# A change to a kernel

A Trainium2 kernel in Tile. Each change is traced through the code before it is run; then its result is given, and at the end why.

## The inputs

From the reference program:

~~~python
D_MODEL = 1024
BATCH = 1
SEQ = 1024
DEPTH = 1
A_WIDTH = 256
A_GROUPS = 4
A_GDIM = A_WIDTH // A_GROUPS
CHUNK = 128
B_WIDTH = 256
POOL_WINDOWS = (2, 4, 8, 16)
B_GROUPS = len(POOL_WINDOWS)
B_GDIM = B_WIDTH // B_GROUPS
C_HEADS = 4
C_HEAD_DIM = 64
C_VDIM = 2 * C_HEAD_DIM
C_QK_WIDTH = C_HEADS * 2 * C_HEAD_DIM
C_V_WIDTH = C_HEADS * C_VDIM
Q_BLOCK = 128
N_BUCKETS = 32
MAX_EXACT = 16
MAX_DISTANCE = 128
IN_COLS = 2 * A_WIDTH + B_WIDTH + 2 * C_QK_WIDTH + C_V_WIDTH
N_BRANCH = 3
D_FF = 2816
CONV_WIDTH = 3
EPS = 1e-6
kernel_name = 'hybrid_gated_parallel_block'
_drawn_inputs = setup_inputs
def setup_inputs(seed: int = 0) -> dict:
    key = jax.random.key(seed)
    ks = jax.random.split(key, 24)
    L, D = DEPTH, D_MODEL
    def nrm(k, shape, scale):
        return jax.random.normal(k, shape, jnp.float32) * scale
    def gain(k, shape):
        return 1.0 + nrm(k, shape, 0.05)
    return {
        'x': nrm(ks[0], (BATCH, SEQ, D), 1.0),
        'attn_norm_g': gain(ks[1], (L, D)),
        'w_in': nrm(ks[2], (L, D, IN_COLS), D ** -0.5),
        'w_gate': nrm(ks[3], (L, D, N_BRANCH * D), D ** -0.5),
        'b_gate': nrm(ks[4], (L, N_BRANCH * D), 0.01),
        'sgu_ln_g': gain(ks[5], (L, A_WIDTH)),
        'sgu_ln_b': nrm(ks[6], (L, A_WIDTH), 0.01),
        'sgu_w': nrm(ks[7], (L, A_GROUPS, CHUNK, CHUNK), CHUNK ** -0.5),
        'sgu_b': gain(ks[8], (L, A_GROUPS, CHUNK)),
        'proj_a': nrm(ks[9], (L, A_WIDTH, D), A_WIDTH ** -0.5),
        'pool_w': nrm(ks[10], (L, B_GROUPS, B_GDIM, B_GDIM), B_GDIM ** -0.5),
        'pool_scale': gain(ks[11], (L, B_WIDTH)),
        'proj_b': nrm(ks[12], (L, B_WIDTH, D), B_WIDTH ** -0.5),
        'diff_lam': nrm(ks[13], (L, 4, C_HEAD_DIM), 0.1),
        'diff_subln_g': gain(ks[14], (L, C_VDIM)),
        'proj_c': nrm(ks[15], (L, C_V_WIDTH, D), C_V_WIDTH ** -0.5),
        'w_out': nrm(ks[16], (L, D, D), D ** -0.5),
        'ffn_norm_g': gain(ks[17], (L, D)),
        'w_up': nrm(ks[18], (L, D, 2 * D_FF), D ** -0.5),
        'conv_w': nrm(ks[19], (L, CONV_WIDTH, D_FF), CONV_WIDTH ** -0.5),
        'conv_b': nrm(ks[20], (L, D_FF), 0.01),
        'w_down': nrm(ks[21], (L, D_FF, D), D_FF ** -0.5),
        'rel_bias': nrm(ks[22], (N_BUCKETS, C_HEADS), 0.5),
        'final_norm_g': gain(ks[23], (D,)),
    }
def setup_inputs(seed=0):
    import zlib
    import numpy as np
    out = dict(_drawn_inputs(seed))
    spreads = {}
    factors = {'b_gate': 8.0,
     'sgu_ln_g': 4.987,
     'sgu_ln_b': 59.285,
     'sgu_b': 3.891,
     'pool_scale': 2.778,
     'diff_lam': 8.0,
     'diff_subln_g': 2.968,
     'conv_b': 24.651,
     'ffn_norm_g': 3.481}
    for name, (base, spread) in spreads.items():
        noise = np.random.default_rng([zlib.crc32(name.encode()), seed]).standard_normal(out[name].shape)
        drawn = base * np.exp(spread * noise) if base else spread * noise
        out[name] = jnp.asarray(drawn.astype(out[name].dtype))
    for name, factor in factors.items():
        out[name] = (out[name] * factor).astype(out[name].dtype)
    return out
~~~

## The kernel

This version passes the check below. Parts that the changes do not touch are left out, as marked.

~~~python
import math
from contextlib import ExitStack
import numpy as np
import concourse.bass as bass
import concourse.tile as tile
from concourse import mybir
from concourse.masks import make_identity
from concourse._compat import with_exitstack
F32 = mybir.dt.float32
I32 = mybir.dt.int32
F32R = mybir.dt.float32r
AF = mybir.ActivationFunctionType
ALU = mybir.AluOpType
AX = mybir.AxisListType
P = 128
D = 1024
S = 1024
KT = D // P
NH = 512
DFF = 2816
FT = DFF // P
NHEAD = 4
NREL = 1151
PASSES = ((0, 0), (0, 1), (1, 0))
C_GA, C_GF, C_GO = 0, 8, 16
C_BG = 24
C_CB = C_BG + 24
C_CW = C_CB + FT
C_PS = C_CW + 3 * FT
C_SG = C_PS + 2
C_IW = C_SG + 1
C_CI = C_IW + 2
C_END = C_CI + 32
W_LG, W_LB = 0, 256
W_BS = 512
W_LAM = W_BS + 256
W_END = W_LAM + 256
# ... lines 38 to 57 left out
):
    nc = tc.nc
    PSUM = bass.MemoryType.PSUM
    const = ctx.enter_context(tc.tile_pool(name="const", bufs=1))
    sm = ctx.enter_context(tc.tile_pool(name="sm", bufs=2))
    cp = ctx.enter_context(tc.tile_pool(name="cp", bufs=6))
    wp = ctx.enter_context(tc.tile_pool(name="wp", bufs=13))
    ap_ = ctx.enter_context(tc.tile_pool(name="ap", bufs=34))
    dram = ctx.enter_context(tc.tile_pool(name="dram", bufs=1, space=bass.MemoryType.DRAM))
    cnt = [0]
    def nm(s):
        cnt[0] += 1
        return f"{s}_{cnt[0]}"
    def a4(shape=None, dt=F32, n="a"):
        return ap_.tile(shape or [P, S], dt, tag="a", name=nm(n))
    def w4(shape=None, dt=F32, n="w"):
        return wp.tile(shape or [P, S], dt, tag="w", name=nm(n))
    def c2(n="c", dt=F32):
        return cp.tile([P, NH], dt, tag="c", name=nm(n))
    def tiny(n, tag, bufs=4):
        return sm.tile([P, n], F32, tag=tag, name=nm(tag), bufs=bufs)
    def split(hi, lo, src, eng=None):
        nc.scalar.copy(hi, src)
        (eng or nc.vector).tensor_tensor(out=lo, in0=src, in1=hi.bitcast(F32), op=ALU.subtract)
    def half(j):
        return slice(j * NH, (j + 1) * NH)
    def accumulate(dst, src):
        nc.gpsimd.dma_start(out=dst, in_=src, accum_op=ALU.add)
    cs = const.tile([P, C_END], F32, name="cs")
    nc.sync.dma_start(out=cs, in_=cpk)
    ident = const.tile([P, P], F32, name="ident")
    make_identity(nc, ident)
    ones = const.tile([P, P], F32, name="ones")
    nc.vector.memset(ones, 1.0)
    RB = const.tile([P, S], F32, name="RB")
    def col(c):
        return cs[:, c:c + 1]
    def rsqrt(a, n, act=True):
# ... lines 96 to 99 left out
        else:
            nc.vector.tensor_scalar(out=y.bitcast(I32), in0=a.bitcast(I32), scalar1=-0.5, scalar2=float(0x5f3759df),
                                    op0=ALU.mult, op1=ALU.add)
        for _ in range(1 if act else 3):
            nc.vector.scalar_tensor_tensor(out=t, in0=y, scalar=-0.5, in1=y, op0=ALU.mult, op1=ALU.mult)
            nc.vector.tensor_tensor(out=t, in0=t, in1=a, op=ALU.mult)
            nc.vector.scalar_tensor_tensor(out=y, in0=t, scalar=1.5, in1=y, op0=ALU.add, op1=ALU.mult)
        return y
    def ss_cols(ps, sq, nt, nk, k):
        for t in range(nt):
            c = t * nk + k
            nc.tensor.matmul(ps[:, c:c + 1], lhsT=sq[:, t * P:(t + 1) * P], rhs=ones[:, 0:1],
                             start=True, stop=True)
    def bcast_rows(rs, nt, dst, pool):
        for g in range(0, nt, 4):
            pb = pool()
            for j in range(4):
                nc.tensor.matmul(pb[:, j * P:(j + 1) * P], lhsT=rs[:, g + j:g + j + 1].broadcast_to([P, P]),
                                 rhs=ident, start=True, stop=True)
            nc.scalar.copy(dst[:, g * P:(g + 4) * P], pb)
    def rms4(sq, hs, pool):
        rms4b(rms4a(sq, pool), hs, pool)
    def rms4a(sq, pool):
        ps = pool()
        ss_cols(ps, sq, 4, 1, 0)
        t = tiny(4, "ssum")
        nc.vector.tensor_scalar(out=t, in0=ps[:, :4], scalar1=1.0 / D, scalar2=1e-6, op0=ALU.mult, op1=ALU.add)
        return rsqrt(t, 4)
    def rms4b(r, hs, pool):
        bcast_rows(r, 4, RB[:, hs], pool)
    def add_sq(acc, blk, alloc):
        if acc is None:
            acc = alloc()
            nc.scalar.activation(out=acc, in_=blk, func=AF.Square)
            return acc
        sq = c2("sq")
        nc.scalar.activation(out=sq, in_=blk, func=AF.Square)
        accumulate(acc, sq)
        return acc
    def op1(src, n="op", eng=None):
        t = a4([P, 2, NH], F32R, n)
        split(t[:, 0, :], t[:, 1, :], src, eng)
        return t[:, 0, :], t[:, 1, :]
    def op2(src, alloc, n="op"):
        h, l = alloc([P, 2, NH], F32R, n + "h"), alloc([P, 2, NH], F32R, n + "l")
        split(h, l, src.rearrange("p (a b) -> p a b", a=2))
        return [(h[:, j, :], l[:, j, :]) for j in range(2)]
    def mm3(ps, w, x, first, last, more=False):
        for i, (a, b) in enumerate(PASSES):
            nc.tensor.matmul(ps, lhsT=w[a], rhs=x[b], start=first and i == 0, stop=last and i == 2,
                             skip_group_check=more)
    def wsl(w, j, n=P):
        return w[0][:, j * n:(j + 1) * n], w[1][:, j * n:(j + 1) * n]
    class Act:
        def __init__(self):
            self.b = [[None, None] for _ in range(KT)]
            self.T = [{} for _ in range(4)]
        def winograd(self, xt, j, T4=True):
            t, u = xt[j], xt[j + 4]
            b11, b12, b21, b22 = t[:, :NH], t[:, NH:], u[:, :NH], u[:, NH:]
            e = nc.vector
            e.tensor_tensor(out=b11, in0=b12, in1=b11, op=ALU.subtract)
            e.tensor_tensor(out=b12, in0=b22, in1=b12, op=ALU.subtract)
            e.tensor_tensor(out=b22, in0=b22, in1=b11, op=ALU.subtract)
            t1, t3 = op2(t, a4, "T")
            if T4:
                e.tensor_tensor(out=b21, in0=b21, in1=b22, op=ALU.subtract)
                t4, t2 = op2(u, a4, "T")
                self.T[j].update(T4=t4)
            else:
                t2 = op1(b22, "T2")
            self.T[j].update(T1=t1, T2=t2, T3=t3)
        def block(self, kt, j):
            if (kt // 4, j) != (0, 1):
                self.T[kt % 4]["B%d%d" % (kt // 4 + 1, j + 1)] = self.b[kt][j]
    def prepare(src, eng=nc.gpsimd):
        r1, r2 = w4(n="r1"), w4(n="r2")
        nc.sync.dma_start(out=r1, in_=src[0])
        nc.sync.dma_start(out=r2, in_=src[1])
        a11, a12, a22, a21 = r1[:, :NH], r1[:, NH:], r2[:, :NH], r2[:, NH:]
        s1, s2 = w4(n="s1"), w4(n="s2")
        sub = ALU.subtract
        eng.tensor_tensor(out=s1[:, :NH], in0=a21, in1=a22, op=ALU.add)
        eng.tensor_tensor(out=s1[:, NH:], in0=s1[:, :NH], in1=a11, op=sub)
        eng.tensor_tensor(out=s2[:, :NH], in0=a11, in1=a21, op=sub)
        eng.tensor_tensor(out=s2[:, NH:], in0=a12, in1=s1[:, NH:], op=sub)
        A11, A12 = op2(r1, w4, "A")
        S1, S2 = op2(s1, w4, "S")
        t = w4([P, 2, NH], F32R, "A22")
        split(t[:, 0, :], t[:, 1, :], a22)
        A22 = (t[:, 0, :], t[:, 1, :])
        S3, S4 = op2(s2, w4, "S")
        return A11, A12, A22, S1, S2, S3, S4
    def load_w(src):
        raw = w4(n="wr")
        nc.sync.dma_start(out=raw, in_=src)
        hi, lo = w4(dt=F32R, n="wh"), w4(dt=F32R, n="wl")
        split(hi, lo, raw)
        return hi, lo
    def strassen_pair(src, h, alloc_ps, mid=lambda: None):
        A11, A12, A22, S1, S2, S3, S4 = prepare(src) if isinstance(src, bass.AP) else src
        def prod(ps, w, tn, first, more):
            for j in range(4):
                mm3(ps, wsl(w, j), h.T[j][tn], first and j == 0, j == 3, more)
        def add(o, ps, c):
            nc.vector.tensor_tensor(out=o, in0=ps, in1=c, op=ALU.add)
        b1 = alloc_ps()
        prod(b1, A11, "B11", True, True)
        c_1 = c2()
        nc.scalar.copy(c_1, b1)
        b3 = alloc_ps()
        prod(b3, S1, "T1", True, True)
        prod(b1, S2, "T2", False, True)
        c_2 = c2()
        nc.scalar.copy(c_2, b1)
        mid()
        F1 = a4(n="F1")
        b2 = alloc_ps()
        prod(b2, A12, "B21", True, False)
        add(F1[:, :NH], b2, c_1)
        mid()
        prod(b1, S3, "T3", False, True)
        c_3 = c2()
        nc.scalar.copy(c_3, b1)
        F2 = a4(n="F2")
        add(F2[:, NH:], b3, c_3)
        mid()
        b4 = alloc_ps()
        prod(b4, A22, "T4", True, False)
        add(F2[:, :NH], b4, c_3)
        mid()
        prod(b3, S4, "B22", False, True)
        add(F1[:, NH:], b3, c_2)
        return F1, F2
    st1 = ExitStack()
    p1 = st1.enter_context(tc.tile_pool(name="p1", bufs=6, space=PSUM, reuse_waits="tile"))
    def pb1():
        return p1.tile([P, NH], F32, tag="b", name=nm("b"), bufs=6)
    def pm1():
        return p1.tile([P, NH], F32, tag="m", name=nm("m"), bufs=2)
    xt = [a4(n="x") for _ in range(KT)]
    h = Act()
    R8 = const.tile([P, 8], F32, name="R8")
    warm = tiny(1, "warm", 1)
    nc.scalar.activation(out=warm, in_=ones[:, 0:1], func=AF.Sqrt)
    def load_x(kt, j):
        i = nc.sync.dma_start(out=xt[kt][:, half(j)], in_=xT[kt, :, half(j)])
        if j == 1 and kt == 0:
            tc.keep_in_program_order(i)
    def scaled(kt, j):
        src = xt[kt][:, half(j)]
        t = a4([P, 2, NH], F32R, "hb")
        nc.scalar.mul(t[:, 0, :], src, col(C_GA + kt))
        nc.vector.scalar_tensor_tensor(out=t[:, 1, :], in0=src, scalar=col(C_GA + kt), in1=t[:, 0, :].bitcast(F32),
                                       op0=ALU.mult, op1=ALU.subtract)
        h.b[kt][j] = t[:, 0, :], t[:, 1, :]
        h.block(kt, j)
    acc = {}
    def squares(kt, j):
        k = 2 * j + kt % 2
        src = xt[kt][:, half(j)]
        sq = c2("acc" if kt < 2 else "sq")
        nc.scalar.activation(out=sq, in_=src, func=AF.Square)
        if kt < 2:
            acc[k] = sq
        else:
            nc.vector.tensor_tensor(out=acc[k], in0=acc[k], in1=sq, op=ALU.add)
    def factors(j):
        with tc.high_priority():
            nc.vector.tensor_tensor(out=acc[2 * j], in0=acc[2 * j], in1=acc[2 * j + 1], op=ALU.add)
            ps = pm1()
            ss_cols(ps, acc[2 * j], 4, 1, 0)
            t = tiny(4, "ssum")
            nc.vector.tensor_scalar(out=t, in0=ps[:, :4], scalar1=1.0 / D, scalar2=1e-6, op0=ALU.mult, op1=ALU.add)
            nc.vector.tensor_copy(R8[:, 4 * j:4 * j + 4], rsqrt(t, 4, j == 0))
    def gain(kt):
        nc.scalar.mul(xt[kt], xt[kt], col(C_GA + kt))
    def times_r(F, eng=None):
        (eng or nc.gpsimd).tensor_tensor(out=F, in0=F, in1=RB, op=ALU.mult)
    def load_parts(src, n, small=False):
        raw = None if small else a4(n="wr")
        hi, lo = w4(dt=F32R, n="wh"), w4(dt=F32R, n="wl")
        for k in range(n):
            sl = slice(k * S // n, (k + 1) * S // n)
            r = c2("wr") if small else raw[:, sl]
            nc.sync.dma_start(out=r, in_=src[:, sl])
            split(hi[:, sl], lo[:, sl], r)
            yield hi, lo
    pw = pm1()
    for _ in range(10):
        nc.tensor.matmul(pw[:, :P], lhsT=ones, rhs=ones, start=True, stop=True)
    gens = [load_parts(w_fm[i].rearrange("p a b -> p (a b)"), 4) for i in range(2)]
    load_x(0, 0)
    w_u = [next(g) for g in gens]
    load_x(1, 0)
    uT = [a4(n="uT") for _ in range(2)]
    vg = [a4([P, 4, 256], n="vg") for _ in range(2)]
    rb = const.tile([33, NHEAD], F32, name="rb")
    nc.sync.dma_start(out=rb, in_=rbx)
    frow = dram.tile([NHEAD, NREL], F32, name="frow")
    fsc = dram.tile([NHEAD, P, NREL], F32, name="fsc")
    def rel_bias():
        for c0 in range(0, NREL, NH):
            n = min(NH, NREL - c0)
            oh, fb = c2("oh"), c2("fb")
            nc.sync.dma_start(out=oh[:33, :n], in_=oneh[:, c0:c0 + n])
            pf = pm1()
            nc.tensor.matmul(pf[:NHEAD, :n], lhsT=rb, rhs=oh[:33, :n], start=True, stop=True)
            nc.scalar.mul(fb[:NHEAD, :n], pf[:NHEAD, :n], -1.0)
            nc.sync.dma_start(out=frow[:, c0:c0 + n], in_=fb[:NHEAD, :n])
        for hd in range(NHEAD):
            nc.sync.dma_start(out=fsc[hd], in_=frow[hd:hd + 1, :].broadcast_to([P, NREL]))
    def load_wide():
        wk = a4([P, W_END], n="wk")
        nc.sync.dma_start(out=wk, in_=wpk)
        wpp = a4([P, 6, P], n="wpp")
        wsm, pbd = wpp[:, 0:4], wpp[:, 4:6]
        nc.sync.dma_start(out=wsm, in_=wsT)
        nc.vector.memset(pbd, 0.0)
        nc.sync.dma_start(out=pbd[0:64, :, 0:64], in_=poolw[0])
        nc.sync.dma_start(out=pbd[64:128, :, 64:128], in_=poolw[1])
        for g in range(4):
            nc.gpsimd.affine_select(out=wsm[:, g, :], in_=wsm[:, g, :], pattern=[[1, P]],
                                    compare_op=ALU.is_ge, fill=0.0, base=0, channel_multiplier=-1)
        return wk, wsm, pbd
    def load_V():
        r = [[w4(n="wr") for _ in range(2)] for _ in range(2)]
        for c, k in ((0, 0), (0, 1), (1, 0), (1, 1)):
            nc.sync.dma_start(out=r[c][k], in_=w_tm[1 + c, k].rearrange("p a b -> p (a b)"))
        return r
    def evac_fm(dst, ps, j):
        nc.vector.tensor_tensor(out=dst[:, half(j)], in0=ps, in1=RB[:, half(j)], op=ALU.mult)
    def v_part(j, g, mid=lambda kt: None):
        ps = pb1()
        for t in range(2):
            tt = 2 * g + t
            for kt in range(KT):
                mm3(ps[:, t * 256:(t + 1) * 256], [o[:, tt * P:(tt + 1) * P] for o in h.b[kt][j]],
                    wsl(w_v[kt // 4], kt % 4, 256), kt == 0, kt == KT - 1)
                if kt % 2 == 0:
                    mid(4 * t + kt // 2)
        return ps
    def v_gelu(j, g, ps):
        for t in range(2):
            tt = 2 * g + t
            nc.scalar.activation(out=vg[j][:, tt, :], in_=ps[:, t * 256:(t + 1) * 256], func=AF.Gelu,
                                 scale=R8[:, 4 * j + tt:4 * j + tt + 1])
    def u_gelu(j, pu):
        for i in range(2):
            evac_fm(uT[i], pu[i], j)
            nc.scalar.activation(out=uT[i][:, half(j)], in_=uT[i][:, half(j)], func=AF.Gelu)
    for j in range(2):
        pu = [pb1() for _ in range(2)]
        for kt in range(KT):
            if j == 0 and kt in (1, 2, 3):
                for g in gens:
                    next(g)
            if j == 0 and kt in (1, 3):
                for k in range(kt + 1, kt + 3):
                    load_x(k, 0)
# ... lines 360 to 394 left out
    lam = const.tile([P, 4], F32, name="lam")
# ... lines 396 to 401 left out
    qk_d = dram.tile([8, 2, P, S], F32, name="qk_d")
    v_d = dram.tile([8, P, NH], F32, name="v_d")
    y_d = dram.tile([4, P, S], F32, name="y_d")
    g_d = dram.tile([24, P, S], F32, name="g_d")
    x1_d = dram.tile([KT, P, S], F32, name="x1_d")
    act_d = dram.tile([FT, P, S], F32, name="act_d")
    def values():
        (a11, a12), (a21, a22) = w_V
        TT, sub = nc.vector.tensor_tensor, ALU.subtract
        def operand(raw):
            hi, lo = w4(dt=F32R, n="wh"), w4(dt=F32R, n="wl")
            split(hi, lo, raw)
            return hi, lo
        def prod(banks, w, tn, first, more):
            for t in range(4):
                for j in range(4):
# ... lines 418 to 430 left out
        def copies(dst, banks):
            for b in range(2):
                nc.scalar.copy(dst[b], banks[b])
            return dst
        def store(o, banks, c, r, i):
            for b in range(2):
                TT(out=o[b], in0=banks[b], in1=c[b], op=ALU.add)
                for t in range(2):
                    sl = o[b][:, t * 256:(t + 1) * 256]
                    nc.scalar.mul(sl, sl, R8[:, 4 * i + 2 * b + t:4 * i + 2 * b + t + 1])
                tt = 4 * i + 2 * b
                nc.sync.dma_start(out=v_d[tt:tt + 2, :, r * 256:(r + 1) * 256].rearrange("t p c -> p t c"),
                                  in_=o[b].rearrange("p (t c) -> p t c", t=2))
        def wide(n):
            t = w4([P, 2, NH], n=n)
            return [t[:, 0, :], t[:, 1, :]]
# ... lines 447 to 481 left out
    def layer_norm():
        mv = const.tile([P, 8, 2], F32, name="mv")
        for c in range(8):
            st = tiny(6, "st")
            nc.vector.bn_stats(out=st, in_=vg[c // 4][:, c % 4, :])
            nc.vector.bn_aggr(out=mv[:, c, :], in_=st)
        va = tiny(8, "va")
        nc.vector.tensor_scalar(out=va, in0=mv[:, :, 1], scalar1=1e-5, scalar2=None, op0=ALU.add)
        vr = rsqrt(va, 8, False)
        for c in range(8):
            sl = vg[c // 4][:, c % 4, :]
            nc.vector.tensor_scalar(out=sl, in0=sl, scalar1=mv[:, c, 0:1], scalar2=vr[:, c:c + 1],
                                    op0=ALU.subtract, op1=ALU.mult)
        for g in range(2):
            for off, op in ((W_LG, ALU.mult), (W_LB, ALU.add)):
                bc = wk[:, off:off + 256].unsqueeze(1).broadcast_to([P, 4, 256])
                nc.vector.tensor_tensor(out=vg[g], in0=vg[g], in1=bc, op=op)
    def pooling(zb):
        for f in range(2):
            z = zb[f]
            cur, wdw = z, 1
            nst = 2 if f == 0 else 4
            for step in range(nst):
                nx = w4(n="pw")
                r = slice(0, 128)
                if step == nst - 1:
                    r = slice(64, 128)
                    nc.scalar.copy(nx[0:64], cur[0:64])
                nc.vector.tensor_copy(nx[r, :wdw], cur[r, :wdw])
                nc.vector.tensor_tensor(out=nx[r, wdw:], in0=cur[r, wdw:], in1=cur[r, :S - wdw], op=ALU.add)
                cur, wdw = nx, wdw * 2
                yield
            hd16 = tiny(16, "h16", 2)
            nc.vector.tensor_tensor(out=hd16, in0=cur[:, :16], in1=cs[:, C_CI + 16 * f:C_CI + 16 * f + 16], op=ALU.mult)
            nc.vector.tensor_tensor(out=hd16, in0=hd16, in1=z[:, :16], op=ALU.subtract)
            nc.vector.scalar_tensor_tensor(out=z, in0=cur, scalar=col(C_IW + f), in1=z, op0=ALU.mult,
                                           op1=ALU.subtract)
            nc.vector.tensor_copy(z[:, :16], hd16)
            yield
    def gating(f):
        for g in range(4):
            ps = pm1()
            pv = ps.rearrange("p (c g t) -> p c g t", c=2, g=2)
            for c in range(2):
                ch = 2 * g + c
                nc.tensor.matmul(pv[:, c], lhsT=vg[ch // 4][:, ch % 4, f * P:(f + 1) * P],
                                 rhs=wsm[:, 2 * f:2 * f + 2, :], start=True, stop=True)
            ya = c2("ya")
            for k in range(2):
                r = slice(64 * k, 64 * k + 64)
                yv = ya[r, :256].rearrange("p (c t) -> p c t", c=2)
                bs = wk[r, W_BS + f * P:W_BS + (f + 1) * P].unsqueeze(1).broadcast_to([64, 2, P])
                nc.vector.tensor_tensor(out=yv, in0=pv[r, :, k, :], in1=bs, op=ALU.add)
            us = uT[f][:, g * 256:(g + 1) * 256]
            nc.gpsimd.tensor_tensor(out=us, in0=ya[:, :256], in1=us, op=ALU.mult)
        nc.sync.dma_start(out=y_d[f], in_=uT[f])
    def pool_out(f, z):
        for j in range(2):
            pb = pm1()
            nc.tensor.matmul(pb, lhsT=pbd[:, f, :], rhs=z[:, half(j)], start=True, stop=True)
            yb = c2("yb")
            nc.scalar.mul(yb, pb, col(C_PS + f))
            nc.sync.dma_start(out=y_d[2 + f, :, half(j)], in_=yb)
    for j in range(4):
        h.winograd(xt, j)
    vs = values()
    next(vs)
    layer_norm()
    next(vs)
    next(vs)
    gating(0)
    next(vs)
    gating(1)
    next(vs)
    next(vs)
    wB = prepare(w_qk[0])
    next(vs)
    zb = strassen_pair(wB, h, pb1)
    for z in zb:
        times_r(z, nc.vector)
    def store_qk(i, Fs, eng=None):
        for n_, F in enumerate(Fs):
            times_r(F, eng)
            hi, lo = a4(dt=F32R, n="qh"), a4(dt=F32R, n="ql")
            sc = -0.125 if n_ == 0 else 1.0
            nc.scalar.mul(hi, F, sc)
            nc.vector.scalar_tensor_tensor(out=lo, in0=F, scalar=sc, in1=hi.bitcast(F32),
                                           op0=ALU.mult, op1=ALU.subtract)
            nc.sync.dma_start(out=qk_d[4 * n_ + i, 0], in_=hi.bitcast(F32))
            nc.sync.dma_start(out=qk_d[4 * n_ + i, 1], in_=lo.bitcast(F32))
    for i in range(NHEAD - 1):
        ops = prepare(w_qk[1 + i])
        if i == 0:
            pl = pooling(zb)
        store_qk(i, strassen_pair(ops, h, pb1, lambda: next(pl, None)), nc.vector)
    for _ in pl:
        pass
    def pool_outs():
        for f in range(2):
            for _ in range(2):
                yield
            pool_out(f, zb[f])
    po_ = pool_outs()
    def load_head(hd):
        H = heads[hd] = dict(qkl=[])
        for c in range(2):
            q, kh, kl = (a4(dt=F32R, n=n) for n in ("qs", "kh", "kl"))
            r = slice(64 * c, 64 * c + 64)
            for dst, src in ((q[0:64], qk_d[hd, 0, r]), (q[64:128], qk_d[hd, 1, r]),
                             (kh[0:64], qk_d[4 + hd, 0, r]), (kh[64:128], qk_d[4 + hd, 0, r]),
                             (kl[0:64], qk_d[4 + hd, 1, r]), (kl[64:128], qk_d[4 + hd, 1, r])):
                nc.sync.dma_start(out=dst.bitcast(F32), in_=src)
            H["qkl"].append((q, kh, kl))
            if c == 0:
                H["T"] = a4(n="T")
                base = fsc[hd]
                skew = bass.AP(tensor=base.tensor, offset=base.offset + P - 1, ap=[[NREL - 1, P], [1, S]])
                nc.sync.dma_start(out=H["T"], in_=skew)
            yield
        H["V"] = a4([P, 8, P], n="V")
        nc.sync.dma_start(out=H["V"], in_=v_d[:, :, hd * P:(hd + 1) * P].rearrange("t p c -> p t c"))
        yield
        H["s0"], H["ss"] = tiny(8, "s0", 2), tiny(8, "so", 2)
        H["O"] = a4([P, 8, P], n="O")
    heads = {}
    first_head = load_head(0)
    JP = (3, 2, 0, 1)
    JL = (3, 2, 1, 0)
    tiles = [(hd, 2 * jp + 1 - k) for hd in range(NHEAD) for jp in (JP if hd < 3 else JL) for k in range(2)]
    st, AH = {}, {}
    score_bank = [pm1]
    def scores(t, c):
# ... lines 614 to 616 left out
        H = heads[hd]
        W = (i + 1) * P
        if c == 0:
            if W <= NH:
                b = a4([P, 2, NH], n="sc")
                st[t] = dict(pr=[b[:, 0, :], b[:, 1, :]], s=[])
            else:
                st[t] = dict(pr=[a4(n="sc"), a4(n="sc")], s=[])
        q, kh, kl = H["qkl"][c]
        sc_ = st[t]["pr"][c]
        mx = tiny(2, "mx")
        chunks = [(0, min(NH, W))] + ([(NH, W - NH)] if W > NH else [])
        for n_, (c0, n) in enumerate(chunks):
            ps = score_bank[0]()
            qs = q[:, i * P:(i + 1) * P]
            nc.tensor.matmul(ps[:, :n], lhsT=qs, rhs=kh[:, c0:c0 + n], start=True, stop=False)
            nc.tensor.matmul(ps[:, :n], lhsT=qs, rhs=kl[:, c0:c0 + n], start=False, stop=True)
            o = (7 - i) * P + c0
            nc.vector.tensor_tensor_reduce(
                out=sc_[:, c0:c0 + n], in0=ps[:, :n], in1=H["T"][:, o:o + n], scale=1.0,
                scalar=mx[:, 0:1] if n_ else 3.0e38,
                op0=ALU.add, op1=ALU.min, accum_out=mx[:, n_:n_ + 1])
        nm_ = mx[:, n_:n_ + 1]
        sum_ = H["s0"][:, i:i + 1] if c == 0 else tiny(1, "s1")
        nc.scalar.activation(out=sc_[:, :W], in_=sc_[:, :W], func=AF.Exp, bias=nm_, scale=-1.0, accum_out=sum_)
        st[t]["s"].append(sum_)
    for n_ in range(12):
        Fs = strassen_pair(w_gate[n_], h, pb1, lambda: next(po_, None))
        for k, F in enumerate(Fs):
            m = 2 * n_ + k
            times_r(F)
            nc.scalar.activation(out=F, in_=F, func=AF.Sigmoid, bias=col(C_BG + m), scale=1.0)
            nc.sync.dma_start(out=g_d[m], in_=F)
    zero = tiny(1, "zero", 1)
    nc.gpsimd.tensor_scalar(out=zero, in0=Fs[0][:, S - 1:], scalar1=0.0, scalar2=None, op0=ALU.mult)
    nc.scalar.activation(out=lam[:, 2:4], in_=lam[:, 0:2], func=AF.Exp, bias=zero)
    lam_init = 0.8 - 0.6 * math.exp(0.0)
    nlam = const.tile([P, 1], F32, name="nlam")
    nc.vector.tensor_tensor(out=nlam, in0=lam[:, 3:4], in1=lam[:, 2:3], op=ALU.subtract)
    nc.vector.tensor_scalar(out=nlam, in0=nlam, scalar1=-lam_init, scalar2=None, op0=ALU.add)
    def first_tiles():
        for _ in range(2):
            next(first_head)
        yield
        for _ in first_head:
            pass
        yield
        scores(0, 0)
        yield
    early = first_tiles()
    last_qk = strassen_pair(w_qk[NHEAD], h, pb1, lambda: next(early, None))
    for _ in early:
        pass
    st1.close()
    def pb3():
        return p3.tile([P, NH], F32, tag="b", name=nm("b"), bufs=8)
    def strassen_full(src, w, nsl, x_d, out, done, tail=None, LL=4):
        vec, sub, add = nc.vector, ALU.subtract, ALU.add
        LS, LP = 2, 2
        items = [(p, j) for p in (0, 1, 2, 3, 5, 4) for j in range(nsl)]
        RATE = 3
        T = {}
        def blocks(j):
            t, u = src(j), src(j + nsl)
            return t[:, :NH], t[:, NH:], u[:, :NH], u[:, NH:]
        def operand(alloc, blk, n):
            t = alloc([P, 2, NH], F32R, n)
            split(t[:, 0, :], t[:, 1, :], blk)
            return t[:, 0, :], t[:, 1, :]
        halves = {}
        def wh(p, k, lo_, c):
            if (p, c, k // 2) not in halves:
                n = min(2, nsl - k // 2 * 2)
                t = w4([P, 2, NH], n="fr")
                nc.sync.dma_start(out=t[:, :n, :], in_=w[lo_ + k // 2 * 2:lo_ + k // 2 * 2 + n, :, half(c)].rearrange(
                    "t p c -> p t c"))
                halves[p, c, k // 2] = t
            return halves[p, c, k // 2][:, k % 2, :]
        def wfull(p, j):
            if (p, j) not in halves:
                t = w4(n="fr")
                nc.sync.dma_start(out=t, in_=w[j])
                halves[p, j] = t
            return halves[p, j]
        s2 = {}
        def keep(j):
            if j // 2 not in s2:
                s2[j // 2] = w4([P, 2, NH], n="S2")
            return s2[j // 2][:, j % 2, :]
# ... lines 706 to 742 left out
        def splits(p, j):
            T[p, j] = [(operand(w4, wb, "fw"), operand(a4, tb, "ft")) for wb, tb in T[p, j]]
        def mm(banks, op, j, first, more, n=nsl):
            wo, to = op
            for d in range(4):
                mm3(banks[d], (wo[0][:, d * P:(d + 1) * P], wo[1][:, d * P:(d + 1) * P]), to,
                    first and j == 0, j == n - 1, more)
        B = {}
        bg = []
        def later(due, f, *a):
            bg.append((due, f, a))
        def start(d, j, bank):
            t = out(d, j)
            nc.scalar.copy(t, bank)
            accumulate(t, x_d[d, :, half(j)])
        def plus(d, j, bank):
            t = out(d, j)
            vec.tensor_tensor(out=t, in0=t, in1=bank, op=ALU.add)
        def fin(d, j, due):
            for f in done(d, j):
                later(due, f)
        def after(p):
            R4 = range(4)
            if p == 0:
                for d in R4:
                    later(1, start, d, 0, B[0][d])
            if p == 1:
                for d in R4:
                    plus(d, 0, B[1][d])
                for d in R4:
                    fin(d, 0, 3)
            if p == 2:
                for d in R4:
                    start(d, 1, B[0][d])
                for d in R4:
                    later(3, start, 4 + d, 1, B[2][d])
            if p == 3:
                for d in R4:
                    start(4 + d, 0, B[0][d])
                    later(4, plus, 4 + d, 1, B[0][d])
                for d in R4:
                    fin(4 + d, 1, 5)
            if p == 5:
                for d in R4:
                    plus(d, 1, B[2][d])
                    fin(d, 1, 5)
# ... lines 789 to 793 left out
        NL = 4 if tail else 0
        hold = []
        stages = [[loads, LL, 0], [sums, LS, 0], [splits, LP, 0]]
        for n in range(-LL, len(items)):
            for st_ in stages:
                ahead = n + st_[1] + (NL if tail and n >= len(items) - nsl else 0)
                while st_[2] <= min(ahead, len(items) - 1):
                    st_[0](*items[st_[2]])
                    st_[2] += 1
            if n >= 0:
                p, j = items[n]
                if j == 0:
                    for u in [u for u in bg if u[0] < seq.index(p)]:
                        bg.remove(u)
                        u[1](*u[2])
                if j == 0 and p in (0, 1, 2, 4):
                    B[p] = [pb3() for _ in range(4)]
                ops = T.pop((p, j))
                if p == 4 and j >= nsl - NL:
                    hold.append(ops[0])
                elif p == 2:
                    mm(B[0], ops[0], j, False, True)
                    mm(B[2], ops[1], j, True, True)
                else:
                    mm(B[(0, 1, 2, 0, 4, 2)[p]], ops[0], j, p in (0, 1, 4), p not in (1, 4), nsl - NL * (p == 4))
                for u in bg[:RATE]:
                    bg.remove(u)
# ... lines 821 to 836 left out
    ngain = const.tile([P, KT], F32, name="ngain")
    nc.scalar.mul(ngain, cs[:, C_GF:C_GF + KT], -1.0)
    tprep = [], []
    def op_g(src, g, n):
        t = a4([P, 2, NH], F32R, n)
        nc.scalar.mul(t[:, 0, :], src, g)
        nc.vector.scalar_tensor_tensor(out=t[:, 1, :], in0=src, scalar=g, in1=t[:, 0, :].bitcast(F32),
                                       op0=ALU.mult, op1=ALU.subtract)
        return t[:, 0, :], t[:, 1, :]
    def done1(d, j):
# ... lines 847 to 849 left out
        STT = nc.vector.scalar_tensor_tensor
        def store():
            nc.sync.dma_start(out=x1_d[d, :, half(j)], in_=blk)
        def square():
            if j not in stat:
                stat[j] = a4([P, NH], n="ssb")
                nc.scalar.activation(out=stat[j], in_=blk, func=AF.Square)
            else:
                sq = c2("sq")
                nc.scalar.activation(out=sq, in_=blk, func=AF.Square)
                accumulate(stat[j], sq)
        def operand():
            if (d // 4, j) == (1, 1):
                nc.scalar.mul(blk, blk, g2)
                hh.b[d][j] = op1(blk, "hb")
            else:
                hh.b[d][j] = op_g(blk, col(C_GF + d), "hb")
            hh.block(d, j)
        b = x1[i][:, :NH], x1[i][:, NH:], x1[i + 4][:, :NH], x1[i + 4][:, NH:]
        def t1():
            nc.vector.tensor_tensor(out=b[0], in0=b[1], in1=b[0], op=ALU.subtract)
            hh.T[i]["T1"] = op_g(b[0], g1, "T1")
        def t2():
            STT(out=b[1], in0=b[1], scalar=n1, in1=b[3], op0=ALU.mult, op1=ALU.add)
            STT(out=b[3], in0=b[0], scalar=n1, in1=b[3], op0=ALU.mult, op1=ALU.add)
            hh.T[i]["T2"] = op1(b[3], "T2")
        def t3():
            hh.T[i]["T3"] = op1(b[1], "T3")
        def t4():
            STT(out=b[2], in0=b[2], scalar=g2, in1=b[3], op0=ALU.mult, op1=ALU.subtract)
            hh.T[i]["T4"] = op1(b[2], "T4")
# ... lines 881 to 889 left out
    p2 = st2.enter_context(tc.tile_pool(name="p2", bufs=2, space=PSUM, reuse_waits="tile"))
    def pt2(tag, bufs):
        def f():
            return p2.tile([P, NH], F32, tag=tag, name=nm(tag), bufs=bufs)
        return f
    score_bank[0], pat, pms, pmm = pt2("sc", 3), pt2("at", 2), pt2("ms", 1), pt2("mm", 2)
    def combine(t):
        if not 0 <= t < len(tiles):
            return
        W = (tiles[t][1] + 1) * P
        pr, sums = st[t]["pr"], st[t]["s"]
        nr = tiny(1, "nr")
        nc.vector.reciprocal(out=nr, in_=sums[1])
        nc.vector.scalar_tensor_tensor(out=nr, in0=nr, scalar=sums[0], in1=nlam, op0=ALU.mult, op1=ALU.mult)
        nc.vector.scalar_tensor_tensor(out=pr[0][:, :W], in0=pr[1][:, :W], scalar=nr, in1=pr[0][:, :W],
                                       op0=ALU.mult, op1=ALU.add)
# ... lines 906 to 918 left out
    def attend(t):
        hd, i = tiles[t]
        H = heads[hd]
        po = pms()
        for kb in range(i + 1):
            nc.tensor.matmul(po[:, :P], lhsT=AH[t][:, kb, :], rhs=H["V"][:, kb, :], start=kb == 0, stop=kb == i)
            if kb % 4 == 3:
                yield
        nc.scalar.copy(H["O"][:, i, :], po[:, :P])
        junk = c2("sq")
        nc.scalar.activation(out=junk[:, :P], in_=po[:, :P], func=AF.Square, accum_out=H["ss"][:, i:i + 1])
        yield
    ycv = [[None, None] for _ in range(NHEAD)]
    def sub_norm(hd, js, pool):
        H = heads[hd]
# ... lines 934 to 941 left out
        for k in range(0, n, 4):
            O = H["O"][:, c, :][:, k:k + 4, :]
# ... lines 944 to 951 left out
    def load_p(m, g, eng=nc.vector):
        raw = c2(n="pr")
        nc.sync.dma_start(out=raw, in_=w_proj[m, :, 4 * g:4 * g + 4, :].rearrange("p a b -> p (a b)"))
        hl = w4([P, 2, NH], F32R, "ph")
        split(hl[:, 0, :], hl[:, 1, :], raw, eng)
        return hl[:, 0, :], hl[:, 1, :]
    def load_yab(i):
        raw = w4(n="yr")
        nc.sync.dma_start(out=raw, in_=y_d[i])
        h, l = w4([P, 2, NH], F32R, "yv"), w4([P, 2, NH], F32R, "yv")
        split(h, l, raw.rearrange("p (a b) -> p a b", a=2))
        return [(h[:, j, :], l[:, j, :]) for j in range(2)]
    mg = []
    abs_ = {}
    def ab(m):
        if m not in abs_:
            abs_[m] = a4(n="ga"), a4(n="gb"), load_p(m, 0)
            nc.sync.dma_start(out=abs_[m][0], in_=g_d[m])
            nc.sync.dma_start(out=abs_[m][1], in_=g_d[8 + m])
        return abs_[m]
# ... lines 972 to 990 left out
    def pre_c(m):
        if m < KT and m not in gcs:
            gcs[m] = a4(n="gc")
            nc.sync.dma_start(out=gcs[m], in_=g_d[16 + m])
            wcs[m] = load_p(m, 1, nc.vector)
    def merge_c(banks):
        for n_, (j, m) in enumerate((j, m) for j in (1, 0) for m in range(KT)):
            for k in range(3):
                pre_c(m + k)
            ps = banks[n_ % len(banks)]()
            for ki in range(NHEAD):
                mm3(ps, wsl(wcs[m], ki), ycv[ki][j], ki == 0, ki == NHEAD - 1)
            gc = gcs[m][:, half(j)]
            nc.vector.tensor_tensor(out=gc, in0=ps, in1=gc, op=ALU.mult)
            accumulate(mg[m][:, half(j)], gc)
            yield
    wo = strassen_full(lambda k: mg[k], w_out, 4, xT, lambda d, j: x1[d][:, half(j)], done1)
    LL = 4
# ... lines 1009 to 1029 left out
        for _ in avs:
# ... lines 1031 to 1044 left out
    for _ in avs:
        pass
    for _ in filler:
        pass
    for g in lates:
        for _ in g:
            pass
    lates = sub_norm(3, (0,), pms)
    n_ = 0
    for _ in mc:
# ... lines 1055 to 1058 left out
    for _ in lates:
        pass
    st2.close()
    p3 = ctx.enter_context(tc.tile_pool(name="p3", bufs=8, space=PSUM, reuse_waits="tile"))
    for n, _ in enumerate(wo):
# ... lines 1064 to 1068 left out
    for n_, j in enumerate((1, 0)):
        ps = [pb3() for _ in range(2)]
# ... lines 1071 to 1082 left out
    def rms_mid():
        for j in (1, 0):
            rs[j] = rms4a(stat[j], pb3)
            yield
            rms4b(rs[j], half(j), pb3)
            yield
        stat.clear()
    def ffn_act(f, F1, F2):
        def cw(k):
            return col(C_CW + 3 * f + k)
# ... lines 1093 to 1104 left out
    def act_tile(f):
        if f not in act:
            act[f] = a4(n="act")
            nc.sync.dma_start(out=act[f], in_=act_d[f])
        return act[f]
    x2 = {}
    ndone[:] = [0, 0]
    def out2(d, j):
        if (d // 2, j) not in x2:
            x2[d // 2, j] = a4([P, 2, NH], n="x2")
        return x2[d // 2, j][:, d % 2, :]
    def scale_out(k, j, sl, r, eng):
        for d in (2 * k, 2 * k + 1):
            xs = out2(d, j)[:, sl]
            if eng is nc.gpsimd:
                nc.scalar.mul(xs, xs, col(C_GO + d))
                eng.tensor_tensor(out=xs, in0=xs, in1=r, op=ALU.mult)
            else:
                eng.scalar_tensor_tensor(out=xs, in0=xs, scalar=col(C_GO + d), in1=r, op0=ALU.mult, op1=ALU.mult)
        o = outT[2 * k:2 * k + 2, :, half(j)]
        nc.sync.dma_start(out=o[:, :, sl].rearrange("d p c -> p d c"), in_=x2[k, j][:, :, sl])
    def done2(d, j):
        blk = out2(d, j)
        def square():
            stat[j] = add_sq(stat.get(j), blk, lambda: a4([P, NH], n="ssb"))
        def final():
            ndone[j] += 1
            if ndone[j] == 8:
                warm = tiny(1, "warm", 1)
                nc.scalar.activation(out=warm, in_=ones[:, 0:1], func=AF.Sqrt)
                rms4(stat[j], half(j), pb3)
                later2.extend(range(4))
        return [square, final]
    later2 = []
    def tail2(hold):
        for k in later2:
            scale_out(k, 1, slice(0, NH), RB[:, half(1)], nc.gpsimd)
        NQ = 2
        n = NH // NQ
        nt = n // P
        sums = [pb3() for _ in range(NQ)]
        def ss(q, src, k):
            for t in range(nt):
                nc.tensor.matmul(sums[q][:, 5 * t + k:5 * t + k + 1], lhsT=src[:, t * P:(t + 1) * P],
                                 rhs=ones[:, 0:1], start=True, stop=True)
        def finish(q):
            t = tiny(4, "ssum")
            nc.vector.tensor_reduce(out=t[:, :nt], in_=sums[q][:, :5 * nt].rearrange("p (t k) -> p t k", k=5), axis=AX.X,
                                    op=ALU.add)
            nc.vector.tensor_scalar(out=t[:, :nt], in0=t[:, :nt], scalar1=1.0 / D, scalar2=1e-6, op0=ALU.mult,
                                    op1=ALU.add)
            r = rsqrt(t[:, :nt], nt)
            yield
            pb = pb3()
            for t in range(nt):
                nc.tensor.matmul(pb[:, t * P:(t + 1) * P], lhsT=r[:, t:t + 1].broadcast_to([P, P]), rhs=ident,
                                 start=True, stop=True)
            sl = slice(q * n, (q + 1) * n)
            nc.scalar.copy(RB[:, sl], pb[:, :n])
            for k in range(4):
                scale_out(k, 0, sl, RB[:, sl], nc.gpsimd if k <= (2, 0)[q] else nc.vector)
            yield
        pend, fins = None, iter(())
        for q in range(NQ):
            sl = slice(q * n, (q + 1) * n)
            for d in range(4):
                ps = pb3()
                for i, (wo, to) in enumerate(hold):
                    mm3(ps[:, :n], (wo[0][:, d * P:(d + 1) * P], wo[1][:, d * P:(d + 1) * P]),
                        (to[0][:, sl], to[1][:, sl]), i == 0, i == len(hold) - 1)
                if d == 0:
                    ss(q, stat[0][:, sl], 4)
                if pend:
                    pend()
                    pend = None
                if d in (0, 2):
                    next(fins, None)
                xs = out2(4 + d, 0)[:, sl]
                nc.vector.tensor_tensor(out=xs, in0=ps[:, :n], in1=xs, op=ALU.add)
                sq = c2("sq")
                nc.scalar.activation(out=sq[:, :n], in_=xs, func=AF.Square)
                pend = lambda q=q, d=d, sq=sq: ss(q, sq, d)
            if q == NQ - 1:
                pend()
                for _ in finish(q):
                    pass
            else:
                fins = finish(q)
    LL2 = 4
# ... lines 1194 to 1196 left out
    def last_pair():
        for _ in range(LL2):
            next(wd)
        yield
        ffn_act(FT - 2, *prev)
        yield
    lp = last_pair()
    for f in range(1, FT):
        ops = w1 if f == 1 else prepare(w_up[f], nc.vector if f == 2 else nc.gpsimd)
        F = strassen_pair(ops, hh, pb3, lambda: next(lp if f == FT - 1 else rm, None))
        if f == 1:
# ... lines 1208 to 1211 left out
    for _ in range(3):
        next(wd)
    ffn_act(FT - 1, *prev)
    for _ in wd:
        pass
def _t5_bucket():
    n = np.maximum(np.arange(1024), 0)
    nf = np.maximum(n, 1).astype(np.float32)
    import jax.numpy as jnp
    large = 16 + (jnp.log(jnp.asarray(nf) / 16) / math.log(128 / 16) * 16).astype(jnp.int32)
    large = np.minimum(np.asarray(large), 31)
    return np.where(n < 16, n, large)
# ... lines 1224 to 1226 left out
    def cols(v, n):
        return v.reshape(n, P).T
    def blocks(w):
        n = w.shape[1] // P
        return c(w.reshape(KT, P, n, P).transpose(2, 1, 0, 3))
    def pairs(wa, wb):
        a, b = (w.reshape(2, 4, P, -1, P).transpose(3, 2, 0, 1, 4) for w in (wa, wb))
        return c(np.stack([a, b[:, :, ::-1]], 1).reshape(-1, 2, P, D))
# ... lines 1235 to 1278 left out
_INS = ['xT', 'cpk', 'wpk', 'oneh', 'rbx', 'wsT', 'poolw', 'w_fm', 'w_tm', 'w_qk', 'w_gate',
        'w_proj', 'w_out', 'w_up', 'w_down']
def kernel(**inputs):
    import concourse.bacc as _bacc
    from concourse.bass_utils import run_bass_kernel_spmd as _run
    arrays = _layout({k: np.asarray(v) for k, v in inputs.items()})
    nc = _bacc.Bacc("TRN2", target_bir_lowering=False, num_devices=1)
    args = [nc.dram_tensor(f"in_{n}", arrays[n].shape, F32, kind="ExternalInput").ap() for n in _INS]
    out = nc.dram_tensor("out", (KT, P, S), F32, kind="ExternalOutput").ap()
    with tile.TileContext(nc, schedule_with_timeline_sim=True) as tc:
        trunk_kernel(tc, *args, out)
    r = _run(nc, [{f"in_{n}": arrays[n] for n in _INS}], core_ids=[0])
    return np.ascontiguousarray(r.results[0]["out"].reshape(D, S).T)[None]
~~~

## The check

Each version is built for the chip and then run in the instruction-level simulator with its race detector on. The run must end, and the outputs must be finite and agree with the reference within bounds. A version can fail by a data race, a semaphore race, a deadlock, NaN or inf, wrong values, a read of memory that it has not written, or a refusal by the build. The simulator fills memory that was never written with NaN and refuses most reads of bytes that still belong to an earlier tile. Tile gives a tile its slot at its first write; tiles of one tag take their slots in the order in which the code first writes them, while other ready work may be reordered; a deadlock over slots is found when the kernel is built.

## Change 1, to the kernel above

~~~diff
--- before.py
+++ after.py
@@ -144,10 +144,11 @@
         h, l = alloc([P, 2, NH], F32R, n + "h"), alloc([P, 2, NH], F32R, n + "l")
         split(h, l, src.rearrange("p (a b) -> p a b", a=2))
         return [(h[:, j, :], l[:, j, :]) for j in range(2)]
+    last_mm = [None]
     def mm3(ps, w, x, first, last, more=False):
         for i, (a, b) in enumerate(PASSES):
-            nc.tensor.matmul(ps, lhsT=w[a], rhs=x[b], start=first and i == 0, stop=last and i == 2,
-                             skip_group_check=more)
+            last_mm[0] = nc.tensor.matmul(ps, lhsT=w[a], rhs=x[b], start=first and i == 0, stop=last and i == 2,
+                                          skip_group_check=more)
     def wsl(w, j, n=P):
         return w[0][:, j * n:(j + 1) * n], w[1][:, j * n:(j + 1) * n]
     class Act:
@@ -310,10 +311,9 @@
         for hd in range(NHEAD):
             nc.sync.dma_start(out=fsc[hd], in_=frow[hd:hd + 1, :].broadcast_to([P, NREL]))
     def load_wide():
-        wk = a4([P, W_END], n="wk")
+        wk = w4([P, W_END], n="wk")
         nc.sync.dma_start(out=wk, in_=wpk)
-        wpp = a4([P, 6, P], n="wpp")
-        wsm, pbd = wpp[:, 0:4], wpp[:, 4:6]
+        wsm, pbd = w4([P, 4, P], n="wsm"), w4([P, 2, P], n="pbd")
         nc.sync.dma_start(out=wsm, in_=wsT)
         nc.vector.memset(pbd, 0.0)
         nc.sync.dma_start(out=pbd[0:64, :, 0:64], in_=poolw[0])
@@ -522,10 +522,11 @@
         for g in range(4):
             ps = pm1()
             pv = ps.rearrange("p (c g t) -> p c g t", c=2, g=2)
-            for c in range(2):
-                ch = 2 * g + c
-                nc.tensor.matmul(pv[:, c], lhsT=vg[ch // 4][:, ch % 4, f * P:(f + 1) * P],
-                                 rhs=wsm[:, 2 * f:2 * f + 2, :], start=True, stop=True)
+            with tc.issue_after(last_mm[0].ins):
+                for c in range(2):
+                    ch = 2 * g + c
+                    nc.tensor.matmul(pv[:, c], lhsT=vg[ch // 4][:, ch % 4, f * P:(f + 1) * P],
+                                     rhs=wsm[:, 2 * f:2 * f + 2, :], start=True, stop=True)
             ya = c2("ya")
             for k in range(2):
                 r = slice(64 * k, 64 * k + 64)
@@ -547,13 +548,11 @@
     vs = values()
     next(vs)
     layer_norm()
-    next(vs)
-    next(vs)
+    for _ in range(4):
+        next(vs)
     gating(0)
     next(vs)
     gating(1)
-    next(vs)
-    next(vs)
     wB = prepare(w_qk[0])
     next(vs)
     zb = strassen_pair(wB, h, pb1)
@@ -569,19 +568,23 @@
                                            op0=ALU.mult, op1=ALU.subtract)
             nc.sync.dma_start(out=qk_d[4 * n_ + i, 0], in_=hi.bitcast(F32))
             nc.sync.dma_start(out=qk_d[4 * n_ + i, 1], in_=lo.bitcast(F32))
+    def pool_outs():
+        for f in range(2):
+            yield
+            with tc.issue_after(last_mm[0].ins):
+                pool_out(f, zb[f])
     for i in range(NHEAD - 1):
         ops = prepare(w_qk[1 + i])
         if i == 0:
             pl = pooling(zb)
-        store_qk(i, strassen_pair(ops, h, pb1, lambda: next(pl, None)), nc.vector)
+        store_qk(i, strassen_pair(ops, h, pb1, lambda: (next(pl, None), next(pl, None))), nc.vector)
+        if i == 0:
+            for _ in pl:
+                pass
+        if i == 1:
+            pl = pool_outs()
     for _ in pl:
         pass
-    def pool_outs():
-        for f in range(2):
-            for _ in range(2):
-                yield
-            pool_out(f, zb[f])
-    po_ = pool_outs()
     def load_head(hd):
         H = heads[hd] = dict(qkl=[])
         for c in range(2):
@@ -641,7 +644,7 @@
         nc.scalar.activation(out=sc_[:, :W], in_=sc_[:, :W], func=AF.Exp, bias=nm_, scale=-1.0, accum_out=sum_)
         st[t]["s"].append(sum_)
     for n_ in range(12):
-        Fs = strassen_pair(w_gate[n_], h, pb1, lambda: next(po_, None))
+        Fs = strassen_pair(w_gate[n_], h, pb1)
         for k, F in enumerate(Fs):
             m = 2 * n_ + k
             times_r(F)
@@ -773,7 +776,8 @@
                     fin(d, 0, 3)
             if p == 2:
                 for d in R4:
-                    start(d, 1, B[0][d])
+                    with tc.high_priority():
+                        start(d, 1, B[0][d])
                 for d in R4:
                     later(3, start, 4 + d, 1, B[2][d])
             if p == 3:
@@ -1162,7 +1166,10 @@
             sl = slice(q * n, (q + 1) * n)
             nc.scalar.copy(RB[:, sl], pb[:, :n])
             for k in range(4):
-                scale_out(k, 0, sl, RB[:, sl], nc.gpsimd if k <= (2, 0)[q] else nc.vector)
+                if k <= (2, 0)[q]:
+                    scale_out(k, 0, sl, RB[:, sl], nc.gpsimd)
+                else:
+                    scale_out(k, 0, sl, pb[:, :n], nc.vector)
             yield
         pend, fins = None, iter(())
         for q in range(NQ):
~~~

### Trace

1. The diff, hunk by hunk.
- `mm3` records its latest matmul in `last_mm`; no operand changes.
- `load_wide`: `wk`, `wsm`, `pbd` move from two tiles of tag "a" (34 slots) to three tiles of tag "w" (13 slots).
- `gating`: matmuls into PSUM tag "m" are queued behind `last_mm` on TensorE.
- `gating(0)` and `gating(1)` are traced two `next(vs)` later.
- `pooling` advances two steps per `mid()`; `pool_outs` moves into the third `w_qk` trip, under `issue_after`.
- The gate loop loses its `mid` callback.
- `start(d, 1, B[0][d])` gets high priority.
- `finish`: VectorE `scale_out` reads PSUM `pb[:, :n]` in place of `RB[:, sl]`.

2. Shapes in tag "w". `W_END` = 512+256+256 = 1024 fp32, 4096 bytes per partition, the size of the default `[P, S]` tile. `wsm` is 2048 bytes and `pbd` 1024 bytes. The slot size stays 4096 and no pool grows. `wsm` is filled by `dma_start(out=wsm, in_=wsT)` and `pbd` by `memset(pbd, 0.0)`, so every byte is written under its own name.

3. Lifetimes of the three tiles. `wk` is last read, among the printed lines, in `gating(1)` through `bs`. `wsm` is last read by the matmuls of `gating(1)`. `pbd` is last read in `pool_out(1, zb[1])`, in trip i = 2. During `values`, up to `gating(1)`, three of 13 slots are pinned and 10 remain. After that one is pinned and 12 remain.

4. Is 12 enough for `prepare`? First writes in order: r1, r2, s1, s2, Ah, Al, Sh, Sl, A22, Sh, Sl: 11 tiles. r1 dies after the `op2(r1, ...)` split, s1 after its split, r2 after `split(..., a22)`, s2 after the last split. Seven remain for the products. None of those releases needs a "w" tile beyond these 11, so a lone `prepare` with `pbd` needs at most 12 and completes.

5. Trip i = 0, with pooling. Held: `pbd` plus seven operands, 8 slots. `pooling` yields 2+1 times for f = 0 and 4+1 for f = 1, 8 in all. `strassen_pair` calls `mid()` four times, two steps each, so all 8 are consumed; the trailing `for _ in pl` only ends the generator. Each `nx = w4(n="pw")` reads `cur`; the earlier `cur` dies once the next is written, and the last dies at `scalar_tensor_tensor(out=z, in0=cur, ...)`. At most two are needed at once: 10 of 13. The chain depends only on `zb` after `times_r`.

6. Trip order. i = 0: pooling finishes. i = 1: `pl` is exhausted, `next(pl, None)` returns None; afterwards `pl = pool_outs()`. i = 2: the first `mid()` makes two calls; call one stops at the yield for f = 0, call two runs `pool_out(0, zb[0])` and stops at the yield for f = 1. The second `mid()` runs `pool_out(1, zb[1])` and ends. Both run once, after the pooling writes to `z` are traced, so Tile orders the read behind them. `y_d[2]` and `y_d[3]` are written before `load_yab`. `po_` has no remaining printed use.

7. Does `pbd` wait on a later slot? `prepare(w_qk[3])` precedes `pool_out` in program order, and needs 11 of the 12 free once trip 1's operands are released by its own matmuls. `pool_out` is queued behind the last matmul of `prod(b1, S2, "T2", ...)` or `prod(b2, A12, ...)`, which need only those operands. The gate loop's `prepare` tiles come later and may wait for `pbd` without a cycle.

8. `issue_after` edges. Each points from a later-traced TensorE instruction to an earlier-traced one. In `gating`, `last_mm[0]` is not updated by the plain matmuls, so all four g trips refer to the same `values` matmul. An edge along program order adds no cycle. `last_mm[0]` is set, since `v_part` ran `mm3` earlier. Inside `pool_out` the ScalarE multiply and the DMA are on other engines and get no edge.

9. PSUM tag "m", two slots. `gating` takes `pm1()` four times; each is released by its two VectorE adds, which need `ya = c2("ya")`. `pool_out` takes one per half, released by `nc.scalar.mul(yb, pb, ...)`. In trip i = 2 tag "c" holds `c_1` and `c_2` at the first `mid()`, plus `yb`: three or four of six. These matmuls use `start=True` in banks of their own tiles, apart from the open groups in `b1` and `b3`, so no written-bits of those groups are cleared.

10. The `values` stretch is the tight place. `load_V` writes four "w" tiles: a11, a12, a21, a22. Each `operand` takes two more (hi, lo), and each `wide` one. With `wk`, `wsm`, `pbd` the base is 7 of 13. One operand pair makes 9; two pairs in flight make 11; two `wide` tiles make 13. Delaying `gating(1)` to the sixth `next(vs)` keeps `wk` and `wsm` pinned through nearly all of `values`. The question is whether the live set that program order forces ever exceeds 10. The body of `values` after `wide`, and the call site of `load_wide`, are left out, as are lines 360 to 394. From the printed lines, an operand pair dies when its `prod` finishes, so the forced set is likely below the in-flight set. `w_v` (`w_v[kt // 4]`, two pairs) and the four tiles of `load_V` may overlap `load_wide`: 4+4+3 = 11. That fits, with little margin. No printed line shows an overflow.

11. Order change of `values` against `gating`. The count of `next(vs)` was 1+2+1+2+1 = 7 and is now 1+4+1+1 = 7. `gating` reads `vg`, `wsm`, `wk`, `uT`, written by `layer_norm` and earlier code; `values` does not write them in its printed part. Tag "a" loses two tiles, so its pressure falls.

12. `tc.high_priority()` around `start`. It alters scheduling order only. The copy `nc.scalar.copy(t, bank)` reads `B[0][d]` before the p = 3 matmuls write it, and the accumulating DMA follows the copy; both dependencies come from tile accesses. The same construct is in `factors`, and here first writes of the `out(d, 1)` tiles stay in code order.

13. PSUM read in `finish`. `scalar_tensor_tensor(out=xs, in0=xs, scalar=col(C_GO + d), in1=r, ...)` has one SBUF tensor, one SBUF pointer scalar and one PSUM tensor. The Trainium skill, PSUM — Partial Sum Buffer, states that VectorE may take one tensor input from PSUM; this meets it. n = 256, nt = 2: the matmuls write columns 0 to 255, exactly `pb[:, :n]`. GpSimd cases keep `RB`: k = 0 to 2 for q = 0, k = 0 for q = 1. ScalarE's `copy(RB[:, sl], pb[:, :n])` and the VectorE reads share a bank, which that page calls a collision when concurrent; both go through the tile `pb`, and Tile serialises two engines on one bank of a tensor. The values equal those copied to `RB`.

14. Banks in `tail2`. `sums` holds 2 of 8; `pb` lives a little longer; `ps` tiles rotate and are released by their adds. For q = 0 the generator runs to its second yield at d = 2 of q = 1. No shortage follows.

15. Weighing. No fault follows from the printed lines. The main risk is a slot deadlock in tag "w" during `values`, possible but resting on unseen lines. The riskiest new access is VectorE's read of `pb[:, :n]`, closed by the matmuls `pb[:, t * P:(t + 1) * P]` that fill it and by the tile's bank ordering. The forecast is a pass, with deadlock as the alternative.

Verdict before the run: it passes the check (chance of passing: 62 in 100).

### Result

The version passed the check. It also gave the right result on a Trainium2 chip.

## Why change 1 passed

A near version deadlocked:

~~~text
DeadlockException: Deadlock detected!
Tile Tl_109_736 (needed by I-738, InstTensorTensor from kernel.py::81) is waiting for a slot of tag 'a' of pool 'ap' (bufs=34); all of that tag's slots are held by Th_100_711, Th_102_718, Th_104_723, Th_106_730, Th_108_735, Th_94_694, Th_96_699, Th_98_706, Tl_101_712, Tl_103_719, Tl_105_724, Tl_107_731, Tl_95_695, Tl_97_700, Tl_99_707, hb_23_131, hb_24_148, hb_25_163, hb_32_194, hb_33_203, hb_34_220, hb_35_229, hb_36_238, hb_54_346, hb_55_349, hb_56_352, hb_57_355, uT_17_121, uT_18_122, vg_19_123, vg_20_124, wk_74_501, wpp_75_503, x_8_92.
[cut]
~~~

From that version to this one (the hunks that bear on the fault; 6 others are left out):

~~~diff
--- before.py
+++ after.py
@@ -311,8 +312,7 @@
             nc.sync.dma_start(out=fsc[hd], in_=frow[hd:hd + 1, :].broadcast_to([P, NREL]))
     def load_wide():
-        wk = a4([P, W_END], n="wk")
+        wk = w4([P, W_END], n="wk")
         nc.sync.dma_start(out=wk, in_=wpk)
-        wpp = a4([P, 6, P], n="wpp")
-        wsm, pbd = wpp[:, 0:4], wpp[:, 4:6]
+        wsm, pbd = w4([P, 4, P], n="wsm"), w4([P, 2, P], n="pbd")
         nc.sync.dma_start(out=wsm, in_=wsT)
         nc.vector.memset(pbd, 0.0)
~~~

The tight place is tag "a" (34 slots) at the last split of `h.winograd(xt, j)`. By the check's rule, a tile gets its slot at its first write and tiles of one tag are first written in code order.

In the near version I-738, likely the subtraction in `split`, waits for a slot for `Tl_109_736`. The message lists 34 holders: 8 `Th`, 7 `Tl`, 12 `hb`, 2 `uT`, 2 `vg`, `wk`, `wpp` and `x_8_92`. The new tile is the 35th. `x_8_92` is likely `xt[7]`, which that subtraction reads, so it cannot be released first.

The lines that keep this version right are `wk = w4([P, W_END], n="wk")` and `wsm, pbd = w4(...), w4(...)`. They remove two holders: 32 plus the new tile is 33 of 34.

The original kernel also had `wk` and `wpp` in "a" and passed. There `gating(0)` followed the third `next(vs)`, and its store to `y_d[0]` likely released `uT[0]` without needing `Tl_109_736`. After the fifth `next(vs)`, `gating(0)` likely sits behind `values` work that needs that tile. The body of `values` and the near version's own `gating` calls are not printed. The price is three pinned tiles in tag "w" (13 slots), which the build accepted; the chip run also gave the right result.

The trace in hindsight. Step 8's "An edge along program order adds no cycle" is false as a rule: a slot wait can make an earlier-written tile wait for a later reader, and an edge that holds that reader back can then close a cycle. Its result stands here because 33 tiles fit in 34 slots. The reasons only partly close the real risk. Step 11 came nearest, with "Tag "a" loses two tiles, so its pressure falls", but it never counted the tag: 35 tiles against 34 slots before the move, 33 after. It checked the later `gating` calls for data only and missed that they hold the two `uT` and two `vg` tiles of tag "a" longer, and so likely need the freed slots. Step 15 ranked tag "w" and the PSUM read as the main risks. The result settles both: tag "w" fits through `values`, and the read is legal and correct. Steps 8 and 10 rested on left-out lines (`prod`, the rest of `values`, the call of `load_wide`).

To carry over. When a change traces a tile's last reader later, count the live tiles of that tile's tag at its peak in code order, including the tile being written and its source. A passing kernel may exceed `bufs` in code order and depend on an early release that the reordering removes.
